# A change to a kernel

A Trainium2 kernel in Tile for eight cores. Each change is traced through the code before it is run; then its result is given, and at the end why.

## The inputs

From the reference program:

~~~python
D_MODEL = 1024
BATCH = 1
SEQ = 512
DEPTH = 2
DEC_BATCH = 1
DEC_SEQ = 256
PAST_LEN = 128
GRID_W = 64
HEAD_DIM = 64
D_FF = 2752
NORM_EPS = 1e-6
ROPE_THETA = 10000.0
Q_BLOCK = 128
NA_HEADS = 8
NA_WIN_ROWS = 8
NA_WIN_COLS = 16
MLA_HEADS = 8
MLA_Q_RANK = 384
MLA_KV_RANK = 256
MLA_NOPE_DIM = 64
MLA_ROPE_DIM = 32
MLA_V_DIM = 64
GQA_HEADS = 16
GQA_KV_HEADS = 4
N_EVEN = (DEPTH + 1) // 2
N_ODD = DEPTH // 2
NA_WIDTH = NA_HEADS * HEAD_DIM
AB_IN_WIDTH = 3 * NA_WIDTH + MLA_Q_RANK + MLA_KV_RANK + MLA_ROPE_DIM
AB_OUT_WIDTH = NA_WIDTH + MLA_HEADS * MLA_V_DIM
C_OUT_WIDTH = GQA_HEADS * HEAD_DIM
C_IN_WIDTH = C_OUT_WIDTH + 2 * GQA_KV_HEADS * HEAD_DIM
kernel_name = "hybrid_grid_encoder_na_mla_gqa"
_drawn_inputs = setup_float32
def setup_float32(seed: int = 0) -> dict:
    key = jax.random.key(0)
    ks = jax.random.split(key, 24)
    def dense(k, shape, fan_in):
        return jax.random.normal(k, shape, jnp.float32) * (fan_in ** -0.5)
    def gain(k, shape):
        return 1.0 + 0.02 * jax.random.normal(k, shape, jnp.float32)
    return {
        "x_prompt": jax.random.normal(ks[0], (BATCH, SEQ, D_MODEL), jnp.float32),
        "x_sample": jax.random.normal(ks[1], (DEC_BATCH, DEC_SEQ, D_MODEL), jnp.float32),
        "norm_ffn1": gain(ks[2], (DEPTH, D_MODEL)),
        "ffn1_wg": dense(ks[3], (DEPTH, D_MODEL, D_FF), D_MODEL),
        "ffn1_wu": dense(ks[4], (DEPTH, D_MODEL, D_FF), D_MODEL),
        "ffn1_wd": dense(ks[5], (DEPTH, D_FF, D_MODEL), D_FF),
        "norm_mix": gain(ks[6], (DEPTH, D_MODEL)),
        "ab_w_in": dense(ks[7], (N_EVEN, D_MODEL, AB_IN_WIDTH), D_MODEL),
        "ab_na_bias": 0.02 * jax.random.normal(ks[8], (N_EVEN, NA_HEADS, 2 * NA_WIN_ROWS - 1, 2 * NA_WIN_COLS - 1), jnp.float32),
        "ab_q_norm": gain(ks[9], (N_EVEN, MLA_Q_RANK)),
        "ab_w_uq": dense(ks[10], (N_EVEN, MLA_Q_RANK, MLA_HEADS * (MLA_NOPE_DIM + MLA_ROPE_DIM)), MLA_Q_RANK),
        "ab_kv_norm": gain(ks[11], (N_EVEN, MLA_KV_RANK)),
        "ab_w_ukv": dense(ks[12], (N_EVEN, MLA_KV_RANK, MLA_HEADS * (MLA_NOPE_DIM + MLA_V_DIM)), MLA_KV_RANK),
        "ab_w_out": dense(ks[13], (N_EVEN, AB_OUT_WIDTH, D_MODEL), AB_OUT_WIDTH),
        "c_w_in": dense(ks[14], (N_ODD, D_MODEL, C_IN_WIDTH), D_MODEL),
        "c_q_norm": gain(ks[15], (N_ODD, HEAD_DIM)),
        "c_k_norm": gain(ks[16], (N_ODD, HEAD_DIM)),
        "c_w_out": dense(ks[17], (N_ODD, C_OUT_WIDTH, D_MODEL), C_OUT_WIDTH),
        "norm_ffn2": gain(ks[18], (DEPTH, D_MODEL)),
        "ffn2_wg": dense(ks[19], (DEPTH, D_MODEL, D_FF), D_MODEL),
        "ffn2_wu": dense(ks[20], (DEPTH, D_MODEL, D_FF), D_MODEL),
        "ffn2_wd": dense(ks[21], (DEPTH, D_FF, D_MODEL), D_FF),
        "final_norm": gain(ks[22], (D_MODEL,)),
    }
def setup_float32(seed=0):
    import zlib
    import numpy as np
    out = dict(_drawn_inputs(seed))
    spreads = {}
    factors = {'norm_ffn1': 4.479,
     'norm_mix': 8.0,
     'ab_na_bias': 8.0,
     'ab_q_norm': 8.0,
     'ab_kv_norm': 8.0,
     'c_q_norm': 8.0,
     'c_k_norm': 8.0,
     'norm_ffn2': 5.111,
     'final_norm': 2.825}
    for name, (base, spread) in spreads.items():
        noise = np.random.default_rng([zlib.crc32(name.encode()), seed]).standard_normal(out[name].shape)
        drawn = base * np.exp(spread * noise) if base else spread * noise
        out[name] = __import__('jax').numpy.asarray(drawn.astype(out[name].dtype))
    for name, factor in factors.items():
        out[name] = (out[name] * factor).astype(out[name].dtype)
    return out
def setup_inputs():
    return {k: jnp.asarray(v).astype(jnp.bfloat16) for k, v in setup_float32(0).items()}
~~~

## The kernel

This version passes the check below. Parts that the changes do not touch are left out, as marked.

~~~python
import numpy as np
import ml_dtypes
import concourse.bass as bass
from concourse import mybir
BF = mybir.dt.bfloat16
F32 = mybir.dt.float32
HF = mybir.dt.float16
RF = mybir.dt.float32r
I32 = mybir.dt.int32
ALU = mybir.AluOpType
ACTF = mybir.ActivationFunctionType
AX = mybir.AxisListType
EPS = 1e-6
KT = 8
DFF = 344
FT = [(0, 128), (128, 128), (256, 88)]
ORD = (2, 0, 1)
ALL = ("core_a", "core_b", "hbm")
NEG = -1.0e30
def input_shard_spec():
    return {
        "x_prompt": (None, ALL, None),
        "x_sample": (None, ALL, None),
        "ffn1_wg": (None, None, ALL),
        "ffn1_wu": (None, None, ALL),
        "ffn1_wd": (None, ALL, None),
        "ffn2_wg": (None, None, ALL),
        "ffn2_wu": (None, None, ALL),
        "ffn2_wd": (None, ALL, None),
        "ab_na_bias": (None, ALL, None, None),
        "ab_w_uq": (None, None, ALL),
        "ab_w_ukv": (None, None, ALL),
        "c_w_out": (None, ALL, None),
    }
def _rope_angles(tok, rot):
    row = (tok // 64).astype(np.float32)
    col = (tok % 64).astype(np.float32)
    ad = rot // 2
    inv = np.float32(10000.0) ** (-np.arange(0, ad, 2, dtype=np.float32) / np.float32(ad))
    return np.concatenate([row[:, None] * inv, col[:, None] * inv], axis=-1)
def _chunk_tokens(c):
    r = np.arange(8)[:, None]
    j = np.arange(32)[None, :]
    if c < 2:
        return (64 * r + 32 * c + j).reshape(-1)
    return (32 * r + j).reshape(-1)
def _mla_tables():
    cq = np.zeros((128, 3, 256), np.float32)
    sq = np.zeros((128, 3, 256), np.float32)
    ck = np.zeros((128, 3, 256), np.float32)
    for c in range(3):
        ang = _rope_angles(_chunk_tokens(c), 32)
        cs, sn = np.cos(ang).T, np.sin(ang).T
        cc = np.concatenate([cs, cs], 0)
        ss = np.concatenate([sn, sn], 0)
        cq[:64, c] = 1.0
        cq[64:96, c] = cc
        cq[96:128, c] = cc
        sq[64:96, c] = ss
        sq[96:128, c] = ss
        ck[64:96, c] = cc
        ck[96:128, c] = ss
    return cq, sq, ck
def _gqa_table():
    t = np.zeros((128, 2, 3, 2, 64), np.float32)
    for c in range(3):
        ang = _rope_angles(_chunk_tokens(c), 64)
        for a in range(2):
            v = ang[128 * a:128 * a + 128]
            t[:, 0, c, a] = np.concatenate([np.cos(v), np.cos(v)], -1)
            t[:, 1, c, a] = np.concatenate([np.sin(v), -np.sin(v)], -1)
    return t
class Tasks:
    LAT = {"P": 0.12, "D": 0.14, "A": 0.2, "X": 0.7, "Z": 0.0}
    def __init__(self, slots):
        self.now = 0.0
        self.tasks = []
        self.ev = {}
        self.engine = {e: 0.0 for e in self.LAT}
        self.free = {t: [0.0] * n for t, n in slots.items()}
        self.n = 0
        self.pe = []
        self.filler = None
    def spawn(self, prio, gen):
        self.n += 1
        self.tasks.append([prio, self.n, gen, self.now, ("Z", 0.0)])
    def sig(self, name, lat=0.0):
        self.ev[name] = self.now + lat
    def rel(self, tag, lat=0.0):
        self.free[tag].append(self.now + lat)
    def keep_warm(self, start, d):
        gap = start - self.engine["P"]
        self.pe = [(a, b) for a, b in self.pe if a + b > start - 3.4]
        busy = sum(b for _, b in self.pe)
        if start < 13:
            n = int(gap * 0.9 / 0.213)
        else:
            n = int(min(gap * 0.7, 2.6 - busy) / 0.131)
        if self.filler is not None and gap > 0.3 and n > 0:
            self.filler(n)
            self.pe.append((start - 0.131 * n, 0.131 * n))
        self.pe.append((start, d))
    def _start(self, t):
        w = t[4]
        if isinstance(w, tuple) and w[0] == "w":
            e = self.ev.get(w[1])
            return None if e is None else max(t[3], e)
        if isinstance(w, tuple) and w[0] == "acq":
            f = self.free[w[1]]
            return max(t[3], min(f)) if f else None
        if w[0] == "alt":
            return max(t[3], min(self.engine[e] for e, _ in w[1:]))
        e = w[0] if isinstance(w, tuple) else w[0][0]
        return t[3] if e == "Z" else max(t[3], self.engine[e])
    def run(self):
        while self.tasks:
            best = None
            for t in self.tasks:
                st = self._start(t)
                if st is not None and (best is None or (st, t[0], t[1]) < best[0]):
                    best = ((st, t[0], t[1]), t)
            assert best, [(t[0], t[4], t[2].__name__) for t in self.tasks]
            now, t = best[0][0], best[1]
            w, back = t[4], None
            if isinstance(w, tuple) and w[0] == "acq":
                f = self.free[w[1]]
                f.remove(min(f))
            elif w[0] == "alt":
                d, back = min((max(t[3], self.engine[e]) + d, e) for e, d in w[1:])
                self.engine[back] = d
                now = d + self.LAT[back]
            elif not (isinstance(w, tuple) and w[0] == "w"):
                for e, d in [w] if isinstance(w, tuple) else w:
                    if e == "Z":
                        now += d
                    else:
                        now = max(now, self.engine[e])
                        if e == "P":
                            self.keep_warm(now, d)
                        now += d
                        self.engine[e] = now
                        now += self.LAT[e]
            self.now = t[3] = now
            self.prio = t[0]
            try:
                t[4] = t[2].send(back)
            except StopIteration:
                self.tasks.remove(t)
def _na_mask():
    m = np.zeros((128, 2, 40), np.float32)
    for b in range(2):
        for j in range(32):
            col = 32 * b + j
            st = min(max(col - 8, 0), 48)
            for u in range(40):
                k = 24 * b + u
                if not (st <= k < st + 16):
                    m[j::32, b, u] = NEG
    return m
def kernel(tc, ins, outs):
    nc = tc.nc
    bf = ml_dtypes.bfloat16
    GROUPS = [list(range(8))]
    t_ident = nc.inline_tensor(np.eye(128, dtype=np.float32).astype(bf), name="c_ident")
    mcq, msq, mck = _mla_tables()
    t_mcq = nc.inline_tensor(mcq, name="c_mcq")
    t_msq = nc.inline_tensor(msq, name="c_msq")
    t_mck = nc.inline_tensor(mck, name="c_mck")
    t_gtab = nc.inline_tensor(_gqa_table(), name="c_gtab")
    t_mask = nc.inline_tensor(_na_mask(), name="c_mask")
    tpad = nc.dram_tensor("na_pad", [32, 15, 144], BF)
    from contextlib import ExitStack
    ET = mybir.EngineType
    with ExitStack() as es:
        W = es.enter_context(tc.tile_pool(name="w", bufs=1))
        WK = es.enter_context(tc.tile_pool(name="wk", bufs=2))
        PS = es.enter_context(tc.tile_pool(name="ps", bufs=2, space=bass.MemoryType.PSUM))
        es.enter_context(tc.manual_schedule(engines={ET.PE, ET.Activation, ET.DVE, ET.SP}))
        pid = nc.sync.partition_id()
        T = Tasks({"b": 5, "sm": 2, "act": 2, "xg": 3, "P": 4, "PT": 6, "att": 4, "pair": 3, "gq": 2, "fg": 1})
        sig, rel, spawn = T.sig, T.rel, T.spawn
        x_nat = WK.tile([96, 1024], BF, name="x_nat", tag="H1", bufs=1)
        nc.sync.dma_start(out=x_nat[0:64, :], in_=ins["x_prompt"][0])
        nc.sync.dma_start(out=x_nat[64:96, :], in_=ins["x_sample"][0])
        ident = W.tile([128, 128], BF, name="ident")
        nc.sync.dma_start(out=ident[:], in_=t_ident[:])
        g1_nat = W.tile([16, 128], BF, name="g1_nat")
        nc.scalar.dma_start(out=g1_nat[:], in_=ins["norm_ffn1"].rearrange("l (k p) -> (l k) p", p=128))
        wg, wu, wd = {}, {}, {}
        def ffn_views(i, l):
            wt = W.tile([128, 2 * KT * DFF + 3072], BF, name=f"wt{i}{l}", tag="wt", bufs=3)
            key = (i, l)
            wg[key] = wt[:, 0:KT * DFF].rearrange("p (k f) -> p k f", k=KT)
            wu[key] = wt[:, KT * DFF:2 * KT * DFF].rearrange("p (k f) -> p k f", k=KT)
            v = wt[:, 2 * KT * DFF:].rearrange("p (t d) -> p t d", t=3)
            wd[key] = [v[:, t] for t in range(3)]
            return v
        def load_gu(i, l, nm, dst, gate=None):
            if gate is not None:
                nc.vector.tensor_copy(out=dst[0:1, 0, 0:1], in_=gate)
            nc.sync.dma_start(out=dst, in_=ins[f"ffn{i}_{nm}"][l].rearrange("(k p) f -> p k f", p=128))
        def load_d(i, l, v, gate=None):
            if gate is not None:
                nc.vector.tensor_copy(out=v[0:1, 0, 0:1], in_=gate)
            nc.sync.dma_start(out=v[:, 0:2, :], in_=ins[f"ffn{i}_wd"][l, 0:256].rearrange("(t p) d -> p t d", p=128))
            nc.sync.dma_start(out=v[0:88, 2, :], in_=ins[f"ffn{i}_wd"][l, 256:344])
        wsg = WK.tile([128, KT, DFF], BF, name="wsg", tag="rv0", bufs=1)
        wsu = WK.tile([128, KT, DFF], BF, name="wsu", tag="rv1", bufs=1)
        wsd = WK.tile([128, 3, 1024], BF, name="wsd", tag="rv2", bufs=1)
        load_gu(1, 0, "wg", wsg[:])
        load_gu(1, 0, "wu", wsu[:])
        load_d(1, 0, wsd[:])
        wr = [W.tile([128, KT * DFF + 1024], RF, name=f"wr{i}", tag="wt", bufs=3) for i in range(2)]
        wr2 = W.tile([128, 1024], RF, name="wr2")
        wg[1, 0], wu[1, 0] = (t[:, 0:KT * DFF].rearrange("p (k f) -> p k f", k=KT) for t in wr)
        wd[1, 0] = [wr[0][:, KT * DFF:], wr[1][:, KT * DFF:], wr2[:]]
        g_nat = W.tile([63, 128], BF, name="g_nat")
        nc.sync.dma_start(out=g_nat[0:16, :], in_=ins["norm_ffn1"].rearrange("l (k p) -> (l k) p", p=128))
        nc.sync.dma_start(out=g_nat[16:32, :], in_=ins["norm_mix"].rearrange("l (k p) -> (l k) p", p=128))
        nc.sync.dma_start(out=g_nat[32:48, :], in_=ins["norm_ffn2"].rearrange("l (k p) -> (l k) p", p=128))
        nc.sync.dma_start(out=g_nat[48:56, :], in_=ins["final_norm"].rearrange("(k p) -> k p", p=128))
        nc.sync.dma_start(out=g_nat[56:59, :], in_=ins["ab_q_norm"].rearrange("l (k p) -> (l k) p", p=128))
        nc.sync.dma_start(out=g_nat[59:61, :], in_=ins["ab_kv_norm"].rearrange("l (k p) -> (l k) p", p=128))
        for i, nm in enumerate(("c_q_norm", "c_k_norm")):
            v = ins[nm][0:1, :].unsqueeze(1)
            nc.sync.dma_start(out=g_nat[61 + i:62 + i, :].rearrange("p (o f) -> p o f", o=2), in_=v.to_broadcast([1, 2, 64]))
        warm = W.tile([128, 2], F32, name="warm")
        nc.vector.memset(warm[:], 0.0)
        nc.scalar.activation(out=warm[:, 1:2], in_=warm[:, 0:1], func=ACTF.Tanh)
        ones = W.tile([128, 128], BF, name="ones")
        nc.vector.memset(ones[:], 1.0 / 1024.0)
        ones_f = W.tile([128, 128], F32, name="ones_f")
        nc.vector.memset(ones_f[:], 1.0 / 1024.0)
        ones_r = W.tile([128, 128], RF, name="ones_r")
        nc.vector.tensor_copy(out=ones_r[:], in_=ones_f[:])
        l0 = W.tile([128, 8480], BF, name="l0", tag="wt", bufs=3)
        w_c = l0[:, 0:6144].rearrange("p (k f) -> p k f", k=KT)
        w_uq = l0[:, 6144:6432].rearrange("p (k f) -> p k f", k=3)
        w_uqa = l0[:, 6432:6816].rearrange("p (k f) -> p k f", k=3)
        w_uqb = l0[:, 6816:7200].rearrange("p (k f) -> p k f", k=3)
        w_ukv = l0[:, 7200:7456].rearrange("p (k f) -> p k f", k=2)
        w_abo = l0[:, 7456:8480]
        w_na = W.tile([128, KT, 192], RF, name="w_na")
        wsn = W.tile([128, KT, 192], BF, name="wsn", tag="wci")
        mtab = W.tile([128, 3, 3, 256], F32, name="mtab", tag="tab")
        mcq_t, msq_t, mck_t = mtab[:, 0], mtab[:, 1], mtab[:, 2]
        mask_t = W.tile([128, 2, 40], F32, name="mask_t")
        b_sb = W.tile([15, 128], BF, name="b_sb")
        g_bias = W.tile([128, 2, 12, 40], BF, name="g_bias")
        w_co = W.tile([128, 1024], BF, name="w_co")
        g_qk = W.tile([128, 2, 64], BF, name="g_qk")
        vnp = W.tile([80, 2, 4, 128], HF, name="vnp", tag="vp")
        vns = W.tile([80, 2, 2, 128], HF, name="vns", tag="vs")
        v_na = [[vnp[:, b] for b in range(2)], [vns[:, b] for b in range(2)]]
        v_ml = [W.tile([128, 4, 128], HF, name="v_mlp"), W.tile([128, 2, 128], HF, name="v_mls")]
        v_g = []
        kvw = [[W.tile([128, 8, 40], F32, name=f"kvw{b}", tag=f"kvw{b}") for b in range(2)],
               [W.tile([128, 4, 40], F32, name=f"kvws{b}", tag=f"kvws{b}") for b in range(2)]]
        k_ml = [W.tile([128, 512], F32, name="k_mlp", tag="kq0"), W.tile([128, 256], F32, name="k_mls", tag="kq1")]
        k_g = []
        nc.vector.memset(b_sb[:], 0.0)
        for t in v_na[0] + v_na[1]:
            nc.vector.memset(t[:, :, 64:128], 0.0)
        for t in v_ml:
            nc.vector.memset(t[:, :, 0:64], 0.0)
        nc.vector.memset(w_uqb[:, :, 0:64], 0.0)
        nc.vector.memset(w_c[:, :, 640:704], 0.0)
        qa = W.tile([128, 2, 256], F32, name="qna")
        qb = W.tile([128, 2, 256], F32, name="qml")
        qs = W.tile([128, 2, 256], F32, name="qs")
        q0 = [(qa[:, 0], qb[:, 0]), (qa[:, 1], qb[:, 1]), (qs[:, 0], qs[:, 1])]
        spare = PS.tile([128, 256], F32, name="spare", tag="spare", bufs=1)
        def filler(n):
            for _ in range(n):
                nc.tensor.matmul(spare[:], lhsT=ones[:], rhs=ones[:].unsqueeze(1).to_broadcast([128, 2, 128]), start=True, stop=True)
        filler(18)
        T.filler = filler
        xps = PS.tile([128, 8, 96], BF, name="xps", tag="b", bufs=5)
        for k in range(KT):
            nc.tensor.transpose(xps[:, k, :], x_nat[:, k * 128:(k + 1) * 128], ident[0:96, 0:96])
        xa = W.tile([128, 3, 8, 32], F32, name="xa")
        xT = [xa[:, c] for c in range(3)]
        gps = PS.tile([128, 16], BF, name="gps", tag="sm")
        nc.tensor.transpose(gps[:], g1_nat[:], ident[0:16, 0:16])
        gT1 = W.tile([128, 16], F32, name="gT1")
        ident_h = W.tile([128, 128], HF, name="ident_h")
        ident_f = W.tile([128, 128], F32, name="ident_f")
        gT = W.tile([128, 63], F32, name="gT")
        G_NORM = [gT1[:, 0:8], gT[:, 16:24], gT[:, 32:40], gT[:, 8:16], gT[:, 24:32], gT[:, 40:48], gT[:, 48:56]]
        w_ab = ins["ab_w_in"][0].rearrange("(k p) f -> p k f", p=128)
        def t_load_mix0():
            yield ("w", ("H", 0, ORD[2]))
            nc.vector.tensor_copy(out=w_c[0:1, 0, 0:1], in_=H[ORD[2]][0][0][0:1, 0, 0:1].bitcast(F32))
            nc.sync.dma_start(out=w_c[:, :, 0:640], in_=w_ab[:, :, 1536:2176])
            nc.sync.dma_start(out=w_c[:, :, 704:736], in_=w_ab[:, :, 2176:2208])
            for i in range(3):
                nc.sync.dma_start(out=wsn[:, :, 64 * i:64 * i + 64], in_=w_ab[:, :, bass.ds(pid * 64 + 512 * i, 64)])
            nc.sync.dma_start(out=w_uq, in_=ins["ab_w_uq"][0].rearrange("(k p) f -> p k f", p=128))
            nc.sync.dma_start(out=w_ukv, in_=ins["ab_w_ukv"][0].rearrange("(k p) f -> p k f", p=128))
            nc.sync.dma_start(out=b_sb[:, 48:79], in_=ins["ab_na_bias"][0, 0])
            nc.sync.dma_start(out=mask_t[:], in_=t_mask[:])
            tp_t = tpad[:, :, :].tensor
            nc.sync.dma_start(out=bass.AP(tp_t, 24, [[144, 15], [15 * 144 + 1, 32], [1, 79]]),
                              in_=b_sb[:, 24:103].unsqueeze(1).to_broadcast([15, 32, 79]))
            yield ("X", 7.6)
            nc.sync.dma_start(out=mcq_t, in_=t_mcq[:])
            nc.sync.dma_start(out=msq_t, in_=t_msq[:])
            nc.sync.dma_start(out=mck_t, in_=t_mck[:])
            nc.sync.dma_start(out=w_abo[0:64, :], in_=ins["ab_w_out"][0, bass.ds(pid * 64, 64), :])
            nc.sync.dma_start(out=w_abo[64:128, :], in_=ins["ab_w_out"][0, bass.ds(pid * 64 + 512, 64), :])
            g_raw = W.tile([128, 2, 12, 40], BF, name="g_raw", tag="tg")
            for b in range(2):
                for i in range(4):
                    src = bass.AP(tp_t, (3 - i) * 144 + 63 - 8 * b, [[15 * 144, 32], [144, 12], [1, 40]])
                    nc.sync.dma_start(out=g_raw[32 * i:32 * i + 32, b], in_=src)
            yield ("D", 0.2)
            nc.vector.tensor_scalar(out=w_c[:, :, 736:752], in0=w_c[:, :, 720:736], scalar1=-1.0, scalar2=None, op0=ALU.mult)
            nc.vector.tensor_copy(out=w_c[:, :, 752:768], in_=w_c[:, :, 704:720])
            yield [("A", 0.5), ("D", 0.2), ("A", 0.3)]
            nc.scalar.copy(out=w_uqa[:, :, 0:96], in_=w_uq)
            nc.scalar.copy(out=w_uqa[:, :, 96:128], in_=w_uq[:, :, 64:96])
            for o in (64, 96):
                nc.vector.tensor_scalar(out=w_uqb[:, :, o:o + 16], in0=w_uq[:, :, 80:96], scalar1=-1.0, scalar2=None, op0=ALU.mult)
                nc.scalar.copy(out=w_uqb[:, :, o + 16:o + 32], in_=w_uq[:, :, 64:80])
            sig("w0", 0.5)
            yield ("A", 1.4)
            nc.scalar.copy(out=w_na[:], in_=wsn[:])
            sig("wn")
            yield ("X", 5.5)
            yield ("w", ("H", 1, ORD[0]))
            yield ("D", 1.14)
            for b in range(2):
                nc.vector.tensor_tensor(out=g_bias[:, b], in0=g_raw[:, b], in1=mask_t[:, b].unsqueeze(1).to_broadcast([128, 12, 40]), op=ALU.add)
            sig("bias")
        def t_gains():
            yield ("Z", 13.0)
            yield ("acq", "sm")
            yield [("P", 0.05), ("D", 0.4)]
            gp2 = PS.tile([128, 63], BF, name="gp2", tag="sm")
            nc.tensor.transpose(gp2[:], g_nat[:], ident[0:63, 0:63])
            nc.vector.tensor_copy(out=gT[:], in_=gp2[:])
            rel("sm")
            nc.vector.tensor_scalar(out=gT[:, 56:59], in0=gT[:, 56:59], scalar1=float((384 / 1024) ** 0.5 * 96 ** -0.5), scalar2=None, op0=ALU.mult)
            nc.vector.tensor_scalar(out=gT[:, 59:61], in0=gT[:, 59:61], scalar1=float((256 / 1024) ** 0.5), scalar2=None, op0=ALU.mult)
            nc.vector.tensor_scalar(out=gT[:, 61:62], in0=gT[:, 61:62], scalar1=0.125, scalar2=None, op0=ALU.mult)
        def t_load_rest():
            def gate(st, c):
                if (st, c) not in gates:
                    st, c = list(gates)[-1]
                g = gates[st, c]
                return g.bitcast(F32) if st == 1 else g
# ... lines 352 to 374 left out
            qz.append(W.tile([128, 2, 512], HF, name="qzp", tag="kq0"))
            qz.append(W.tile([128, 2, 256], HF, name="qzs", tag="kq1"))
            v_g.append(W.tile([128, 4, 2, 128], HF, name="v_gp", tag="vp"))
            v_g.append(W.tile([128, 2, 2, 128], HF, name="v_gs", tag="vs"))
            k_g.append(W.tile([128, 512], HF, name="k_gp", tag="kvw0"))
            k_g.append(W.tile([128, 256], HF, name="k_gs", tag="kvws0"))
# ... lines 381 to 387 left out
            w_ci = W.tile([128, KT, 256], BF, name="w_ci", tag="wci")
            tb = W.tile([128, 2, 3, 2, 64], F32, name="gtab", tag="tab")
            tg = W.tile([128, 2, 3, 2, 3, 64], HF, name="gtabg", tag="tg")
# ... lines 391 to 435 left out
        def exchange(c, out, in_, rearrange=None, repeat=None, nm=""):
            print("VT", nm + str(c).strip("c"), T.now)
            with tc.collective(replica_groups=GROUPS, shared_outs=[out[:]], sems=1, stream=f"s{c}") as cc:
                inc = cc.remote_dma_broadcast_einops(out[:], in_[:], remote_sem=cc.sems[0], rearrange=rearrange, repeat=repeat)
                cc.wait_inc(cc.sems[0], inc, acquire=[out[:]])
        def rsqrt(y, x, sfx, steps=2):
            t = WK.tile(list(x.shape), F32, name="nt" + sfx, bufs=1)
            yield ("D", 0.1)
            nc.vector.tensor_scalar(out=y.bitcast(I32), in0=x.bitcast(I32), scalar1=-0.5, scalar2=float(0x5F3759DF), op0=ALU.mult, op1=ALU.add)
            for _ in range(steps):
                yield ("D", 0.1)
                nc.vector.tensor_tensor(out=t[:], in0=y, in1=y, op=ALU.mult)
                yield ("D", 0.1)
                nc.vector.scalar_tensor_tensor(out=t[:], in0=x, scalar=-0.5, in1=t[:], op0=ALU.mult, op1=ALU.mult)
                yield ("D", 0.1)
                nc.vector.scalar_tensor_tensor(out=y, in0=t[:], scalar=1.5, in1=y, op0=ALU.add, op1=ALU.mult)
        MM = 0.131
        def copy(eng, out, in_):
            if eng == "A":
                nc.scalar.copy(out=out, in_=in_)
            else:
                nc.vector.tensor_copy(out=out, in_=in_)
        def mm_k(out, w_of, Hk):
            n, m = len(Hk), len(Hk[0])
            for k in range(n):
                if k * m % 8 == 0:
                    yield ("P", min(8, (n - k) * m) * MM)
                for i in range(m):
                    nc.tensor.matmul(out, lhsT=w_of(k), rhs=Hk[k][i], start=(k == 0 and i == 0), stop=(k == n - 1 and i == m - 1))
        def r8(ap):
            return ap.rearrange("p (r j) -> p r j", r=8)
        def t_xg(st, x, done, c):
            if st == 0:
                yield ("w", "g1")
            yield ("acq", "xg")
            yield ("D", 0.34)
            xg = WK.tile([128, 8, 32], F32, name="xg", bufs=3)
            nc.vector.tensor_tensor(out=xg[:], in0=x, in1=G_NORM[st].unsqueeze(2).to_broadcast([128, 8, 32]), op=ALU.mult)
            done.append(xg)
            sig(("xg", st, c))
        def norm_steps(st, c):
            x = xT[c]
            yield ("A", 0.31)
            sq = WK.tile([128, 8, 32], BF, name=f"sq{c}", bufs=1)
# ... lines 480 to 483 left out
            T.now += 0.5
            yield ("acq", "sm")
            yield ("P", 0.22)
            ss = PS.tile([128, 32], F32, name="ss", tag="sm")
# ... lines 488 to 490 left out
            rs = WK.tile([128, 32], F32, name=f"rs{c}", bufs=1)
            xe = WK.tile([128, 32], F32, name=f"xe{c}", bufs=1)
            nc.vector.tensor_scalar(out=xe[:], in0=ss[:], scalar1=EPS, scalar2=None, op0=ALU.add)
            rel("sm")
            yield from rsqrt(rs[:], xe[:], f"n{c}")
            yield ("w", ("xg", st, c))
            xg = done[0]
            yield from gather_steps(st, c, xg, rs[:])
            rel("xg")
        def gather_steps(st, c, xg, rs):
            split = st < 2
# ... lines 502 to 504 left out
            h = WK.tile([128, 8, 32], dt, name=f"h{c}", tag=f"h{c}", bufs=1)
            nc.vector.tensor_tensor(out=h[:], in0=xg[:], in1=rb, op=ALU.mult)
            if st == 6:
                yield from finish(c, h)
# ... lines 509 to 512 left out
            if st == 0 and c == ORD[0]:
                Hs = WK.tile([128, 2, 8, 4, 32], dt, name=f"H{c}", tag=f"H{c}", bufs=1)
# ... lines 515 to 521 left out
            if st == 4:
                Hn = WK.tile([128, 8, 8, 32], dt, name=f"H{c}", tag=f"H{c}", bufs=1)
# ... lines 524 to 529 left out
            Hn = WK.tile([128, 8, 8, 32], dt, name=f"H{c}", tag=f"H{c}", bufs=1)
# ... lines 531 to 536 left out
        def t_post(st, c, send, scale):
            dt = send.dtype
            yield ("Z", 0.35)
            recv = WK.tile([128, 8, 256], dt, name=f"rv{c}", tag=f"rv{c}", bufs=1)
# ... lines 541 to 543 left out
            if dt == HF:
                yield ("acq", "sm")
                yield ("P", 8 * MM)
                acc = PS.tile([128, 256], F32, name="acc", tag="sm")
# ... lines 548 to 550 left out
                nc.vector.scalar_tensor_tensor(out=x, in0=acc[:], scalar=scale, in1=x, op0=ALU.mult, op1=ALU.add)
                rel("sm")
            else:
                yield ("D", 1.14)
# ... lines 555 to 562 left out
        def finish(c, h):
            yield ("acq", "b")
            yield ("P", 0.8)
            pp = PS.tile([32, 8, 128], HF, name="py", tag="b", bufs=5)
# ... lines 567 to 569 left out
            yn = WK.tile([32, 1024], BF, name=f"yn{c}", tag=f"H{c}", bufs=1)
# ... lines 571 to 574 left out
            Y = W.tile([32, 8, 1024], BF, name=f"Y{c}", tag="wt", bufs=3)
# ... lines 576 to 582 left out
        def t_evac(ps, send, d2, left, done):
            eng = yield ("alt", ("A", 0.48), ("D", 0.6))
            o = send[:, :, d2 * 2:d2 * 2 + 2, :].rearrange("p r d j -> p d r j")
            copy(eng, o, ps[:].rearrange("p d (r j) -> p d r j", r=8))
            rel("b")
            left.pop()
            if not left:
                sig(done)
        def down(w_of, rhs_of, nk, send, done):
            T.ev.pop(done, None)
            left = [0] * 4
            for d2 in range(4):
                yield ("acq", "b")
                yield ("P", 2 * nk * MM)
                ps = PS.tile([128, 2, 256], F32, name="dn", tag="b", bufs=5)
# ... lines 598 to 603 left out
        def t_act(ps, act, f, fn):
            yield ("A", 0.27)
            th = WK.tile([128, 256], F32, name="th", bufs=2)
            nc.scalar.activation(out=th[0:fn, :], in_=ps[0:fn, 0, :], func=ACTF.Tanh, scale=0.5)
            yield ("D", 0.34)
            ga = WK.tile([128, 256], F32, name="ga", bufs=2)
            nc.vector.scalar_tensor_tensor(out=ga[0:fn, :], in0=th[0:fn, :], scalar=1.0, in1=ps[0:fn, 0, :], op0=ALU.add, op1=ALU.mult)
            yield ("D", 0.34)
            nc.vector.tensor_tensor(out=act[0:fn, f, :], in0=ps[0:fn, 1, :], in1=ga[0:fn, :], op=ALU.mult)
            rel("b")
            if f == 2:
                sig(("act", id(act)))
        def t_ffn(st, c, key):
            yield ("w", ("H", st, c))
            yield ("acq", "fg")
            yield ("acq", "act")
            act = WK.tile([128, 3, 256], RF if st == 0 else HF, name="act", bufs=2)
            for f, (f0, fn) in enumerate(FT):
                yield ("acq", "b")
                ps = PS.tile([128, 2, 256], F32, name="gu", tag="b", bufs=5)
                for g, w in ((0, wg[key]), (1, wu[key])):
                    yield from mm_k(ps[0:fn, g, :], lambda k: w[:, k, f0:f0 + fn], H[c])
                spawn(-10, t_act(ps, act, f, fn))
            rel("fg")
            yield ("w", ("act", id(act)))
            gates.pop((st, c), None)
            send = WK.tile([128, 8, 8, 32], F32 if st == 0 else HF, name=f"send{c}", tag=f"H{c}", bufs=1)
            yield from down(lambda t, dt: wd[key][t][0:FT[t][1], dt * 128:(dt + 1) * 128], lambda t: act[0:FT[t][1], t, :], 3, send, ("dn", st, c))
            rel("act")
            T.ev.pop(("act", id(act)))
            spawn(-100, t_post(st, c, send, 0.25))
        def t_out_proj(st, c, w):
            for a in range(2):
                yield ("w", ("o", st, c, a))
            gates.pop((st, c), None)
            send = WK.tile([128, 8, 8, 32], HF, name=f"send{c}", tag=f"H{c}", bufs=1)
            yield from down(lambda t, dt: w[:, dt * 128:(dt + 1) * 128], lambda t: oTs[st, c][:], 1, send, ("dn", st, c))
            spawn(-100, t_post(st, c, send, 1.0))
        def softmax_steps(S, nk, kt, kn):
            w = nk / 512
            yield ("D", 0.1 + 0.5 * w)
            nm = WK.tile([128, 1], F32, name="nm", bufs=6)
# ... lines 646 to 648 left out
            P = WK.tile([128, 512], HF, name="P", bufs=4)
            l = WK.tile([128, 1], F32, name="l", bufs=6)
# ... lines 651 to 653 left out
            rl = WK.tile([128, 1], F32, name="rl", bufs=6)
# ... lines 655 to 659 left out
            pp = PS.tile([128, 4, 128], HF, name="pp", tag="b", bufs=5)
            for t in range(kt):
                nc.tensor.transpose(pp[0:kn, t, :], P[:, t * kn:(t + 1) * kn], ident_h[:])
            rel("P")
            yield ("acq", "PT")
            eng = yield ("alt", ("A", 0.1 + 0.1 * kt), ("D", 0.07 + 0.14 * kt))
            PT = WK.tile([128, 4, 128], HF, name="PT", bufs=6)
            copy(eng, PT[0:kn, 0:kt, :], pp[0:kn, 0:kt, :])
            rel("b")
            return PT
        def t_mla_own(c, h):
            yield ("A", 0.31)
            hl = WK.tile([128, 2, 8, 32], HF, name="hl", bufs=2)
# ... lines 673 to 678 left out
            pl = PS.tile([128, 6, 32], F32, name="pc", tag="b", bufs=5)
# ... lines 680 to 684 left out
            sq = WK.tile([128, 5, 32], RF, name="sqc", bufs=2)
            nc.scalar.activation(out=sq[:], in_=pl[:, 0:5, :], func=ACTF.Square)
            yield ("A", 0.12)
            cT = WK.tile([128, 11, 32], HF, name=f"cT{c}", bufs=1)
            nc.scalar.copy(out=cT[:, 5, :], in_=pl[:, 5, :])
            yield ("D", 0.23)
            cg = WK.tile([128, 5, 32], F32, name="cg", bufs=2)
            nc.vector.tensor_tensor(out=cg[:], in0=pl[:, 0:5, :], in1=gT[:, 56:61].unsqueeze(2).to_broadcast([128, 5, 32]), op=ALU.mult)
            rel("b")
            yield ("acq", "sm")
            yield ("P", 0.25)
            ss = PS.tile([128, 2, 32], F32, name="ssc", tag="sm")
# ... lines 697 to 700 left out
            rs = WK.tile([128, 2, 32], F32, name="rsc", bufs=2)
            xe = WK.tile([128, 2, 32], F32, name="xec", bufs=2)
            nc.vector.tensor_scalar(out=xe[:, 0, :], in0=ss[:, 0, :], scalar1=EPS * 384 / 1024, scalar2=None, op0=ALU.add)
            nc.vector.tensor_scalar(out=xe[:, 1, :], in0=ss[:, 1, :], scalar1=EPS * 256 / 1024, scalar2=None, op0=ALU.add)
            rel("sm")
            yield from rsqrt(rs[:], xe[:], f"c{c}")
            yield ("D", 0.31)
# ... lines 708 to 714 left out
            C[c] = WK.tile([128, 8, 11, 32], HF, name=f"C{c}", tag=f"rv{c}", bufs=1)
# ... lines 716 to 718 left out
        def t_na_proj(c):
# ... lines 720 to 723 left out
            ps = PS.tile([128, 2, 256], F32, name="qkv", tag="b", bufs=5)
# ... lines 725 to 745 left out
        def t_na_v(s):
# ... lines 747 to 749 left out
            for b in range(2):
                yield ("acq", "b")
                yield ("P", n * 0.13)
                pp = PS.tile([128, 4, 128], F32, name="ppv", tag="b", bufs=5)
# ... lines 754 to 760 left out
        def t_mla_proj(c):
# ... lines 762 to 766 left out
            ps = PS.tile([128, 2, 256], F32, name="mq", tag="b", bufs=5)
# ... lines 768 to 770 left out
            t1 = WK.tile([128, 256], F32, name="mt1", tag="th", bufs=2)
            t2 = WK.tile([128, 256], F32, name="mt2", tag="ga", bufs=2)
# ... lines 773 to 782 left out
            pk = PS.tile([128, 256], F32, name="mk", tag="b", bufs=5)
            yield from mm_k(pk[:], lambda k: w_ukv[:, k, :], [[C[c][:, :, 3 + k, :], C[c][:, :, 9 + k, :]] for k in range(2)])
            yield ("A", 0.5)
            kv = WK.tile([128, 256], HF, name="mkv", bufs=1)
# ... lines 787 to 793 left out
            pv = PS.tile([128, 2, 128], HF, name="pvm", tag="b", bufs=5)
# ... lines 795 to 801 left out
        def t_na_head(c, a, PTs):
# ... lines 803 to 806 left out
            m0 = (4 - 4 * a) if s == 0 else 4
            yield ("acq", "att")
            yield ("acq", "b")
            yield ("P", 0.82 * nk / 320)
            S = PS.tile([128, 512], F32, name="Sna", tag="b", bufs=5)
            nc.tensor.matmul(S[:, 0:nk], lhsT=ident[:], rhs=g_bias[:, b, m0:m0 + nr, :].rearrange("p m u -> p (m u)"), start=True, stop=False)
            nc.tensor.matmul(S[:, 0:nk], lhsT=q0[c][0][:, a * 128:a * 128 + 128], rhs=kvw[s][b].rearrange("p r u -> p (r u)"), start=False, stop=True)
            PTs[0] = yield from softmax_steps(S[:, 0:nk], nk, nr // 2, 80)
            rel("att")
            sig(("pt", 1, c, a, 0))
        def t_mla_head(c, a, PTs):
            s = 0 if c < 2 else 1
            nm = 512 if s == 0 else 256
            yield ("acq", "att")
            yield ("acq", "b")
            yield ("P", 1.05 * nm / 512)
            S = PS.tile([128, 512], F32, name="Sml", tag="b", bufs=5)
            nc.tensor.matmul(S[:, 0:nm], lhsT=q0[c][1][:, a * 128:a * 128 + 128], rhs=k_ml[s][:], start=True, stop=True)
            PTs[1] = yield from softmax_steps(S[:, 0:nm], nm, nm // 128, 128)
            rel("att")
            sig(("pt", 1, c, a, 1))
        def t_ab_attn(c, a):
# ... lines 829 to 833 left out
            if a == 0:
                oTs[1, c] = WK.tile([128, 256], HF, name=f"oT{c}", tag=f"oT{c}", bufs=1)
# ... lines 836 to 839 left out
            nm = 512 if s == 0 else 256
            yield ("acq", "pair")
            PTs = [None, None]
            spawn(T.prio, t_na_head(c, a, PTs))
# ... lines 844 to 846 left out
            PTn, PTm = PTs
            yield ("acq", "sm")
            yield ("P", 0.066 * (kt + nm // 128))
            o = PS.tile([128, 128], F32, name="o", tag="sm")
            for t in range(kt):
                nc.tensor.matmul(o[:], lhsT=v_na[s][b][:, t, :], rhs=PTn[0:80, t, :], start=(t == 0), stop=False)
            for t in range(nm // 128):
                nc.tensor.matmul(o[:], lhsT=v_ml[s][:, t, :], rhs=PTm[:, t, :], start=False, stop=(t == nm // 128 - 1))
            rel("PT")
            rel("PT")
            eng = yield ("alt", ("A", 0.2), ("D", 0.2))
            if s == 0:
                copy(eng, oT[:, a * 128:a * 128 + 128], o[:])
            else:
                copy(eng, oT[:].rearrange("p (r b j) -> p b r j", r=4, b=2)[:, a], o[:].rearrange("p (r j) -> p r j", r=4))
            rel("pair")
            rel("sm")
            sig(("o", 1, c, a))
        def t_gqa_proj(c):
            s, o = (0, c * 256) if c < 2 else (1, 0)
            yield ("w", ("H", 4, c))
            yield ("w", "qz")
            yield ("acq", "gq")
            yield ("acq", "b")
            ps = PS.tile([128, 2, 256], F32, name="gp", tag="b", bufs=5)
            for a in range(2):
                yield ("P", 8 * MM)
                for k in range(KT):
                    nc.tensor.matmul(ps[:, a, :], lhsT=H[c][k][0][:, 4 * a:4 * a + 4, :].rearrange("p r j -> p (r j)"), rhs=w_g[0][:, k, :], start=(k == 0), stop=(k == KT - 1))
            left = [0] * 3
            def done():
                left.pop()
                if not left:
                    rel("b")
            T.ev.pop(("grs", c), None)
            spawn(-20, t_gqa_stat(c, ps, done))
            spawn(-15, t_gqa_v(c, ps, done))
            xin = ps[:].rearrange("p a (h d) -> p a h d", h=4)[:, :, 0:3, :]
            y2 = WK.tile([128, 2, 3, 64], F32, name="gy2", bufs=2)
            y1 = WK.tile([128, 2, 3, 64], F32, name="gy1", bufs=2)
            yield ("D", 0.46)
            nc.vector.tensor_tensor(out=y2[:], in0=xin, in1=gtab[0][:, 1, c], op=ALU.mult)
            yield ("D", 0.46)
            nc.vector.tensor_tensor(out=y1[:], in0=xin, in1=gtab[0][:, 0, c], op=ALU.mult)
            done()
            for e in range(2):
                yield ("D", 0.26)
                v = y1[:, :, :, 32 * e:32 * e + 32]
                nc.vector.tensor_tensor(out=v, in0=v, in1=y2[:, :, :, 32 - 32 * e:64 - 32 * e], op=ALU.add)
            yield ("w", ("grs", c))
            yield ("D", 0.46)
            qk = WK.tile([128, 2, 4, 64], HF, name="gqk", bufs=2)
            nc.vector.tensor_tensor(out=qk[:, :, 0:3, :], in0=y1[:], in1=grs[c][:].unsqueeze(3).to_broadcast([128, 2, 3, 64]), op=ALU.mult)
            eng = yield ("alt", ("A", 0.2), ("D", 0.12))
            copy(eng, qk[:, :, 3, :], qk[:, :, 2, :])
            yield ("acq", "sm")
            yield ("P", 0.27)
            tp = PS.tile([128, 2, 256], HF, name="gtp", tag="sm")
            for g in (1, 0):
                for a in range(2):
                    nc.tensor.transpose(tp[:, g, a * 128:a * 128 + 128], qk[:, a, 2 * g:2 * g + 2, :].rearrange("p h d -> p (h d)"), ident_h[:])
            eng = yield ("alt", ("A", 0.28), ("D", 0.22))
            copy(eng, k_g[s][:, o:o + 256], tp[:, 1, :])
            sig(("gk", c))
            for u in range(2):
                eng = yield ("alt", ("A", 0.28), ("D", 0.22))
                copy(eng, qz[s][64 * u:64 * u + 64, u, o:o + 256], tp[64 * u:64 * u + 64, 0, :])
            rel("sm")
            rel("gq")
            sig(("gqq", c))
        grs = {}
        def t_gqa_stat(c, ps, done):
            yield ("A", 0.42)
            sq = WK.tile([128, 2, 3, 64], F32, name="gsq", bufs=2)
            nc.scalar.activation(out=sq[:], in_=ps[:].rearrange("p a (h d) -> p a h d", h=4)[:, :, 0:3, :], func=ACTF.Square)
            done()
            yield ("D", 0.46)
            xe = WK.tile([128, 2, 3], F32, name="gx", bufs=2)
            nc.vector.reduce_sum(out=xe[:], in_=sq[:], axis=AX.X)
            yield ("D", 0.08)
            nc.vector.tensor_scalar(out=xe[:], in0=xe[:], scalar1=1.0 / 64, scalar2=EPS, op0=ALU.mult, op1=ALU.add)
            grs[c] = WK.tile([128, 2, 3], F32, name=f"gr{c}", bufs=1)
            yield from rsqrt(grs[c][:], xe[:], f"g{c}")
            sig(("grs", c))
        def t_gqa_v(c, ps, done):
            s, o = (0, c * 256) if c < 2 else (1, 0)
            t0 = o // 128
            for u in range(2):
                yield ("A", 0.25)
                nc.scalar.copy(out=v_g[s][:, t0:t0 + 2, u, 64 * u:64 * u + 64], in_=ps[:, :, 192:256])
            done()
            sig(("gv", c))
        def t_gqa_head(c, a, u, PTs):
            s, o = (0, c * 256) if c < 2 else (1, 0)
            nk = 512 if s == 0 else 256
            yield ("acq", "att")
            yield ("acq", "b")
            yield ("P", 0.26 * nk / 512)
            S = PS.tile([128, 512], F32, name="Sg", tag="b", bufs=5)
            nc.tensor.matmul(S[:, 0:nk], lhsT=qz[s][:, u, o + a * 128:o + a * 128 + 128], rhs=k_g[s][:], start=True, stop=True)
            PTs[u] = yield from softmax_steps(S[:, 0:nk], nk, nk // 128, 128)
            rel("att")
            sig(("pt", 4, c, a, u))
        def t_gqa_attn(c, a):
            s = 0 if c < 2 else 1
            for cc in ((0, 1), (2,))[s]:
                yield ("w", ("gk", cc))
                yield ("w", ("gv", cc))
            yield ("w", ("gqq", c))
            if a == 0:
                oTs[4, c] = WK.tile([128, 256], HF, name=f"oT{c}", tag=f"oT{c}", bufs=1)
            oT = oTs[4, c]
            n = (512 if s == 0 else 256) // 128
            yield ("acq", "pair")
            PTs = [None, None]
            for u in range(2):
                spawn(T.prio, t_gqa_head(c, a, u, PTs))
            for u in range(2):
                yield ("w", ("pt", 4, c, a, u))
            yield ("acq", "sm")
            yield ("P", 0.132 * n)
            ops = PS.tile([128, 128], F32, name="o", tag="sm")
            for u in range(2):
                for t in range(n):
                    nc.tensor.matmul(ops[:], lhsT=v_g[s][:, t, u, :], rhs=PTs[u][:, t, :], start=(u == 0 and t == 0), stop=(u == 1 and t == n - 1))
            rel("PT")
            rel("PT")
            rel("pair")
            eng = yield ("alt", ("A", 0.2), ("D", 0.2))
            copy(eng, oT[:, a * 128:a * 128 + 128], ops[:])
            rel("sm")
            sig(("o", 4, c, a))
        def t_start(c):
            yield ("D", 0.33)
            nc.vector.tensor_copy(out=xT[c], in_=xps[:, :, 32 * c:32 * c + 32])
            if c == ORD[0]:
                spawn(-90, t_gain1())
            if c == ORD[2]:
                spawn(100, t_zero_q())
            yield from norm_steps(0, c)
        def t_zero_q():
            yield ("Z", 5.0)
            yield ("D", 0.54)
            nc.vector.memset(qa[64:128], 0.0)
            yield ("D", 0.27)
            nc.vector.memset(qs[64:128, 0], 0.0)
        def t_gain1():
            yield ("D", 0.08)
            nc.vector.tensor_copy(out=gT1[:], in_=gps[:])
            sig("g1")
        def t_widen():
            yield ("Z", 0.8)
            yield ("A", 2.4)
            nc.scalar.copy(out=wg[1, 0], in_=wsg[:])
            yield ("A", 2.4)
            nc.scalar.copy(out=wu[1, 0], in_=wsu[:])
            for t, fn in enumerate((128, 128, 88)):
                yield ("A", 0.95)
                nc.scalar.copy(out=wd[1, 0][t][0:fn], in_=wsd[0:fn, t])
            yield ("A", 0.2)
            nc.scalar.copy(out=ident_h[:], in_=ident[:])
            yield ("A", 0.2)
            nc.scalar.copy(out=ident_f[:], in_=ident[:])
        T.now = 4.95
        T.engine = {e: 4.95 for e in T.engine}
        for i, c in enumerate(ORD):
            spawn(-100 + i, t_start(c))
        spawn(-50, t_widen())
        spawn(-200, t_gains())
        spawn(-200, t_load_mix0())
        spawn(-200, t_load_rest())
        RK = {2: (2, 0, 1), 3: (0, 1, 2)}
        for i, c in enumerate(ORD):
            rk = lambda st: RK.get(st, ORD).index(c)
            for st, key in ((0, (1, 0)), (2, (2, 0)), (3, (1, 1)), (5, (2, 1))):
                spawn(st * 10 + rk(st), t_ffn(st, c, key))
            spawn(10 + rk(1), t_na_proj(c))
            spawn(10 + rk(1), t_mla_proj(c))
            spawn(40 + rk(4), t_gqa_proj(c))
            for a in range(2):
                spawn(13 + rk(1), t_ab_attn(c, a))
                spawn(43 + rk(4), t_gqa_attn(c, a))
            spawn(8 + rk(1), t_out_proj(1, c, w_abo))
            spawn(38 + rk(4), t_out_proj(4, c, w_co))
        for s in range(2):
            spawn(12, t_na_v(s))
        T.run()
        print("estimated", T.now)
~~~

## The check

Each version is built for the chip and then run in the instruction-level simulator with its race detector on. The run must end, and the outputs must be finite and agree with the reference within bounds. A version can fail by a data race, a semaphore race, a deadlock, NaN or inf, wrong values, a read of memory that it has not written, or a refusal by the build. The simulator fills memory that was never written with NaN and refuses most reads of bytes that still belong to an earlier tile. Tile gives a tile its slot at its first write; tiles of one tag take their slots in the order in which the code first writes them, while other ready work may be reordered; a deadlock over slots is found when the kernel is built.

## Change 1, to the kernel above

~~~diff
--- before.py
+++ after.py
@@ -177,7 +177,7 @@
         PS = es.enter_context(tc.tile_pool(name="ps", bufs=2, space=bass.MemoryType.PSUM))
         es.enter_context(tc.manual_schedule(engines={ET.PE, ET.Activation, ET.DVE, ET.SP}))
         pid = nc.sync.partition_id()
-        T = Tasks({"b": 5, "sm": 2, "act": 2, "xg": 3, "P": 4, "PT": 6, "att": 4, "pair": 3, "gq": 2, "fg": 1})
+        T = Tasks({"b": 5, "sm": 2, "act": 3, "xg": 3, "P": 4, "PT": 6, "att": 4, "pair": 3, "gq": 2, "fg": 3})
         sig, rel, spawn = T.sig, T.rel, T.spawn
         x_nat = WK.tile([96, 1024], BF, name="x_nat", tag="H1", bufs=1)
         nc.sync.dma_start(out=x_nat[0:64, :], in_=ins["x_prompt"][0])
@@ -1015,7 +1015,7 @@
         spawn(-200, t_gains())
         spawn(-200, t_load_mix0())
         spawn(-200, t_load_rest())
-        RK = {2: (2, 0, 1), 3: (0, 1, 2)}
+        RK = {2: (0, 1, 2), 3: (0, 1, 2), 4: (0, 1, 2)}
         for i, c in enumerate(ORD):
             rk = lambda st: RK.get(st, ORD).index(c)
             for st, key in ((0, (1, 0)), (2, (2, 0)), (3, (1, 1)), (5, (2, 1))):
~~~

### Trace

1. Hunks in order.
 - `T = Tasks({...})`: `"act"` goes from 2 to 3 and `"fg"` from 1 to 3. These are counters in the Python emitter. They touch the SBUF tag `act`, and indirectly the tags `th`, `ga`, `H{c}` and the PSUM tag `b`.
 - `RK`: stage 2 becomes (0, 1, 2), stage 3 keeps (0, 1, 2), and stage 4 gains (0, 1, 2). Only `spawn` priorities change, for `t_ffn` at 2 and for `t_gqa_proj`, `t_gqa_attn` and `t_out_proj` at 4.

2. `RK` first. `RK.get(st, ORD).index(c)` covers every c in 0..2, so there is no lookup error. Stage 2 priorities become 20, 21, 22 for chunks 0, 1, 2. Stage 1 keeps ORD: `t_out_proj(1, c, w_abo)` runs at 8, 9, 10 for chunks 2, 0, 1. So chunk 2 is favoured into stage 2, yet is ranked last inside it.

3. Does a stage 4 reorder lose a producer? `t_gqa_attn` still waits `("gk", cc)`, `("gv", cc)` and `("gqq", c)`, so emission follows the data. Values are unaffected: this closes on those waits. The weight gates in `t_load_rest` are partly left out and are not judged.

4. PSUM `b`: counter 5, tile `bufs=5`. Three ffn tasks may each hold one `gu` bank while waiting for P. That leaves two for `down`, which acquires one at a time and returns it in `t_evac`. The emitter itself does not starve.

5. `th` and `ga` have `bufs=2` and no counter. One f costs two groups of 8 matmuls, 2 x 1.05 = 2.1 us of P, so `t_act` spawns average one per 2.1 us. Each pair is written and read within its own task, on A then D. A third `th` waits for an older DVE read already emitted or soon due; no certain fault follows.

6. `act`: the counter is 3, but `act = WK.tile([128, 3, 256], ..., name="act", bufs=2)` is unchanged. The first write is `nc.vector.tensor_tensor(out=act[0:fn, f, :], ...)` in `t_act` at f = 0. The last reads are the `down` matmuls through `lambda t: act[0:FT[t][1], t, :]`, after which `rel("act")` runs. Before, two live acts matched two slots. Now the emitter can have three live. Their bytes cannot overlap silently, since Tile makes the third first write wait for a release.

7. Can the third first write be emitted before a release is? With `fg` = 1 only one gate/up phase ran at a time. With 3, `best` takes the smallest (start, priority), so a later arrival with a lower number overtakes. Take stage 2, chunk 2 arriving first: it emits f = 0 and writes act slot 0. Chunk 0 (20) arrives and takes P ahead of it, writing slot 1 at its f = 0.

8. Chunk 1 (21) also outranks chunk 2. After chunk 0's f = 2 matmuls, `t_act` needs 0.27 + 0.34 + 0.34 plus latencies 0.12, 0.2, 0.14 and 0.14, about 1.55 us. In that gap P is free, and chunk 1 fits two groups, 2.1 us: its f = 0 is complete. Chunk 0's `down` then takes 4 x 6 x 0.131, about 3.1 us. Chunk 1's `t_act` writes about 1.5 us in, before the last `down` matmul of chunk 0 is emitted. Chunk 2 has not reached f = 2. Three acts are live.

9. What then waits on what? The engines are under `tc.manual_schedule`, so DVE takes the emitted order. DVE stops at chunk 1's act write. If the slot is chunk 2's, its release needs chunk 2's `down`, which needs act writes for f = 1, 2 that stand later on the same DVE queue: a cycle. If it is chunk 0's, `down` matmuls on PE may proceed, but `dn` banks need `t_evac`, and evacuations that `("alt", ...)` gives to D stand behind the stopped write. Banks held by chunk 1 and chunk 2 leave three for four `dn` tiles, so an A evacuation could still break that branch.

10. Correction of scope: step 7 assumes overlapping arrivals. If chunk 2 finishes its 6.3 us of gate/up and `down` before both others arrive, only two acts live together. Arrival comes from `gather_steps` and `t_post`, partly left out. Stage 5 also inverts: arrivals favour 0, 1, 2 against priority 2, 0, 1.

11. Weighing: races and stale reads are closed by Tile's slot wait, and arithmetic is unchanged. The remaining fault is the counter 3 over `bufs=2`, with the priority inversion making three live acts plausible. The forecast is a slot deadlock found at build. If arrivals stay apart, the version passes, with the third `act` write as the riskiest access, closed by the Tile release.

Verdict before the run: it deadlocks (chance of passing: 32 in 100).

### Result

The version deadlocked.

~~~text
concourse.bass_interp.DeadlockException: Deadlock detected!
Tile act_2422 (needed by I-2481, InstTensorTensor from kernel.py::612) is waiting for a slot of tag 'act' (without tag= or offset=, a tile's tag is its name) of pool 'wk' (bufs=2); all of that tag's slots are held by act_2337, act_2372.
If the tiles on a line above must be live at the same time, raise bufs= for their tag or give some of them another tag.
Core 0, ins I-2485, InstTensorScalarPtr from kernel.py::610 deadlocked waiting for instruction I-2481, InstTensorTensor from kernel.py::612 to start in instruction I-2485
Core 0, ins I-2494, InstTensorTensor from kernel.py::612 deadlocked waiting for instruction I-2485, InstTensorScalarPtr from kernel.py::610 to complete in instruction I-2494
Core 0, ins I-2499, InstMatmult from kernel.py::601 deadlocked waiting for instruction I-2494, InstTensorTensor from kernel.py::612 to complete in instruction I-2499
Core 0, ins I-2500, InstMatmult from kernel.py::601 deadlocked waiting for instruction I-2499, InstMatmult from kernel.py::601 to start in instruction I-2500
Core 0, ins I-2501, InstMatmult from kernel.py::601 deadlocked waiting for instruction I-2499, InstMatmult from kernel.py::601 to start in instruction I-2501
Core 0, ins I-2502, InstMatmult from kernel.py::601 deadlocked waiting for instruction I-2494, InstTensorTensor from kernel.py::612 to complete in instruction I-2502
Core 0, ins I-2503, InstMatmult from kernel.py::464 deadlocked waiting for instruct
~~~

## Trying a fix

Steps 6 to 9 found this fault. act_2422 is the third act; I-2481 is its first write and stops DVE, holding I-2485 and I-2494. The `down` matmul I-2499 waits for I-2494, so the slots of act_2337 and act_2372 stay held: step 9's first branch. `"act": 3` must equal `bufs=2`; a third 3072-byte buffer would leave SBUF nearly full.

~~~diff
--- before.py
+++ after.py
@@ -178,5 +178,5 @@
         es.enter_context(tc.manual_schedule(engines={ET.PE, ET.Activation, ET.DVE, ET.SP}))
         pid = nc.sync.partition_id()
-        T = Tasks({"b": 5, "sm": 2, "act": 3, "xg": 3, "P": 4, "PT": 6, "att": 4, "pair": 3, "gq": 2, "fg": 3})
+        T = Tasks({"b": 5, "sm": 2, "act": 2, "xg": 3, "P": 4, "PT": 6, "att": 4, "pair": 3, "gq": 2, "fg": 3})
         sig, rel, spawn = T.sig, T.rel, T.spawn
         x_nat = WK.tile([96, 1024], BF, name="x_nat", tag="H1", bufs=1)
~~~

`rel("act")` follows the last `down` matmul in emitted order, so with two counts a third act's first write always stands behind the reads that free its slot. `"fg": 3` and the new `RK` stay, and two gate/up phases can still overlap. SBUF size is unchanged. The remaining risks are `th` and `ga`, which have no counter, and the weight gates in left-out lines, which may rest on the old stage 2 order. Chance of passing: 77 in 100.

The patched version passed the check.

The patched version, which was not run on a chip, cures the fault: the emitter cannot let a third act's first write stand ahead of the reads that free its slot. It gives up the third live act, so three gate/up phases cannot overlap; `"fg": 3` and `RK` stay. "must equal `bufs=2`" is too strong: it is enough that the count does not exceed `bufs=`. "nearly full" was not tested. Lines 598 to 603 of `down` are left out; that its matmuls are emitted there, before `rel("act")`, is read from line 601 in the message.

## Why change 1 failed

The rule, from Tile's slot behaviour and the emitted order kept on each engine that `tc.manual_schedule` lists, is that the work that frees a tile's slot must not depend on that tile's own first write, neither through data nor by standing behind it on such an engine. `yield ("acq", "act")` ensures it while the counter is no larger than the tile's `bufs=`, because `rel("act")` comes after the last `down` matmul. Before the change, `"act": 2` protected these lines, with `"fg": 1` allowing one gate/up phase at a time.

On a chip. The build stops while the instructions are being ordered, so no program exists and nothing reaches a chip.

The trace in hindsight. The forecast was right. Steps 6 and 9 decided it: counter 3 over two slots, then a cycle through DVE order. The message settles step 9's doubt towards the unfinished-act branch, and step 5's: the named shortage is `act`.

Step 4's "leaves two" is false: `t_act` releases the bank, and `t_ffn` can acquire its next f's bank before that, so one task may hold more than one. Step 9's "leave three" miscounts in the same way.

Step 8 is false in "fits two groups, 2.1 us": the gap is 1.55 us; chunk 1's second group can start at 1.17, after the 0.12 latency of P, and ends outside the gap. Steps 7 and 8 also take priority too far: `best` compares the start before the priority, and a task that has just used P is ready 0.12 us later than one already waiting, so a waiting chunk 2 would take P at 1.05.

Steps 7 to 10 guess arrivals that depend on left-out lines, and the message does not print the stage or the chunks. The patched version keeps the changed `RK` and passes, so the inversion is not enough by itself to cause the deadlock.

To carry over. When a hand-written emitter's slot counter is raised, compare it with the tile's `bufs=`, and check whether the emitter can then place a new tile's first write ahead of the work that finishes and releases an older one.
